# A change to a kernel

A Trainium2 kernel in Tile. Each change is traced through the code before it is run; then its result is given, and at the end why.

## The inputs

From the reference program:

~~~python
D_MODEL = 1024
BATCH = 1
SEQ = 256
DEPTH = 2
CTX_LEN = 256
GRID_W = 64
MLA_HEADS = 8
MLA_NOPE = 64
MLA_ROPE = 32
MLA_V = 64
MLA_QK = MLA_NOPE + MLA_ROPE
Q_LORA = 768
KV_LORA = 256
NA_HEADS = 8
NA_DIM = 64
NA_KH = 8
NA_KW = 16
D_FF = 4 * D_MODEL
N_BRANCH = 2
ROPE_BASE = 10000.0
ROPE_PAIRS = MLA_ROPE // 4
EPS = 1e-6
Q_BLOCK = 128
OFF_CQ = N_BRANCH * D_MODEL
OFF_CKV = OFF_CQ + Q_LORA
OFF_KR = OFF_CKV + KV_LORA
OFF_NA = OFF_KR + MLA_ROPE
IN_COLS = OFF_NA + 3 * NA_HEADS * NA_DIM
N_MIXERS = 4
F32 = jnp.float32
ML_HEADS = 4
ML_DK = 256
ML_DV = 512
ML_QK = ML_HEADS * ML_DK
ML_INNER = ML_HEADS * ML_DV
ML_CHUNK = 64
ML_SPLITS = (ML_QK, 2 * ML_QK, 2 * ML_QK + ML_INNER, 2 * ML_QK + 2 * ML_INNER, 2 * ML_QK + 3 * ML_INNER)
ML_PROJ = 2 * ML_QK + 3 * ML_INNER + 4 * ML_HEADS
AT_HEADS = 16
AT_KV_HEADS = 4
AT_GROUP = AT_HEADS // AT_KV_HEADS
AT_HEAD_DIM = 64
AT_WINDOW = 128
AT_BLOCK = 128
AT_Q = AT_HEADS * AT_HEAD_DIM
AT_KV = AT_KV_HEADS * AT_HEAD_DIM
def setup_inputs(seed=0):
    out = dict(first_inputs(seed))
    for name, value in second_inputs(seed + 1).items():
        if name != "x":
            out[name + "_2"] = value
    return out
def setup_inputs(seed=0):
    import zlib
    import numpy as np
    out = dict(_drawn_inputs(seed))
    spreads = {}
    factors = {'g_attn': 3.339,
     'g_qa': 8.0,
     'g_kva': 3.419,
     'g_mla_q': 8.0,
     'g_mla_k': 8.0,
     'g_na_q': 8.0,
     'g_na_k': 8.0,
     'rpb': 8.0,
     'ctx_2': 3.052,
     'ada_b_2': 8.0,
     'norm_g_2': 8.0,
     'ml_head_g_2': 8.0,
     'at_q_g_2': 8.0,
     'at_k_g_2': 8.0,
     'at_sink_2': 8.0}
    for name, (base, spread) in spreads.items():
        noise = np.random.default_rng([zlib.crc32(name.encode()), seed]).standard_normal(out[name].shape)
        drawn = base * np.exp(spread * noise) if base else spread * noise
        out[name] = __import__('jax').numpy.asarray(drawn.astype(out[name].dtype))
    for name, factor in factors.items():
        out[name] = (out[name] * factor).astype(out[name].dtype)
    return out
~~~

## The kernel

This version passes the check below. Parts that the changes do not touch are left out, as marked.

~~~python
import numpy as np
import concourse.bass as bass
import concourse.tile as tile
from concourse import mybir
F32 = mybir.dt.float32
F32R = mybir.dt.float32r
I32 = mybir.dt.int32
AF = mybir.ActivationFunctionType
ALU = mybir.AluOpType
AX = mybir.AxisListType
P = 128
D = 1024
S = 256
T = 512
# ... lines 15 to 17 left out
OFF_CQ, OFF_CKV, OFF_KR, OFF_NA, IN_COLS = 2048, 2816, 3072, 3104, 4640
CTX, LAT = slice(0, 256), slice(256, 512)
# ... lines 20 to 29 left out
NPV = _n
# ... lines 31 to 35 left out
NRW = _n
# ... lines 37 to 42 left out
NCS = _n
# ... lines 44 to 67 left out
def pack(inp):
    a = {k: np.asarray(v) for k, v in inp.items()}
    col = lambda v: np.ascontiguousarray(v.reshape(-1, P).T)
    pv = np.zeros((P, NPV), np.float32)
# ... lines 72 to 87 left out
    rw = np.zeros((1, NRW), np.float32)
    for l in range(2):
        rw[0, slice(*RW[f"mla_q{l}"])] = a["g_mla_q"][l]
        rw[0, slice(*RW[f"mla_k{l}"])] = a["g_mla_k"][l]
    rw[0, slice(*RW["at_q"])] = a["at_q_g_2"][0]
    rw[0, slice(*RW["at_k"])] = a["at_k_g_2"][0]
    rw[0, slice(*RW["sink"])] = a["at_sink_2"][0]
    rpb = np.zeros((2, 8, 15, 127), np.float32)
    rpb[..., 48:79] = a["rpb"]
    cv = np.stack([a["c"][0], a["c_ctx"], a["c_2"][0], a["c_ctx_2"]])
    return {
# ... lines 99 to 104 stand in the diff
        "w_na_o": a["w_na_o"], "w_out": a["w_out"], "w_ff1": a["w_ff1"], "w_ff2": a["w_ff2"],
# ... lines 106 to 112 stand in the diff
        self.per, self.width = per, width
        self.t = [k.sb.tile([P, 2, per, width], F32R, tag=tag, name="hl") for _ in range((n + per - 1) // per)]
    def ap(self, which, i, cs=slice(None), rows=slice(None)):
        return self.t[i // self.per][rows, which, i % self.per, cs]
class Kernel:
    def __init__(self, tc, i, out, stage=99, dbg=None):
        self.tc, self.nc, self.i, self.out, self.stage, self.dbg = tc, tc.nc, i, out, stage, dbg
    def mark(self, name):
        if getattr(self, "marks", None) is not None:
            self.marks.append((self.nc.next_id(), name))
    def t2(self, shape=None):
        return self.sb.tile(shape or [P, 512], F32, tag="t2", name="t2")
# ... lines 125 to 131 stand in the diff
        v.tensor_scalar(x, src, scale, EPS, ALU.mult, ALU.add)
        v.tensor_scalar(y.bitcast(I32), x.bitcast(I32), -0.5, RSQRT_SEED, ALU.mult, ALU.add)
        v.tensor_scalar(x, x, -0.5, None, ALU.mult)
        for _ in range(3):
            v.tensor_tensor(t, y, y, ALU.mult)
            v.tensor_tensor(t, t, x, ALU.mult)
            v.scalar_tensor_tensor(y, t, 1.5, y, ALU.add, ALU.mult)
        return y
    def split(self, src, hi, lo):
        self.nc.scalar.copy(hi, src)
        self.nc.vector.tensor_tensor(lo, src, hi.bitcast(F32), ALU.subtract)
    def split_scaled(self, src, scale, hi, lo):
        self.nc.scalar.activation(hi, src, AF.Copy if isinstance(scale, float) else AF.Identity, scale=scale)
        self.nc.vector.scalar_tensor_tensor(lo, src, scale, hi.bitcast(F32), ALU.mult, ALU.subtract)
    def mm3(self, ps, a, b, first, last):
        mm = self.nc.tensor.matmul
        mm(ps, a[0], b[0], start=first, stop=False)
        mm(ps, a[0], b[1], start=False, stop=False)
        mm(ps, a[1], b[0], start=False, stop=last)
    def wchunk(self, w, r0, nk, c0, cw):
        n = nk * cw
        raw = self.sb.tile([P, 1024], F32, tag="raw", name="raw")
        rv = raw[:, :n].rearrange("p (k c) -> p k c", k=nk)
        self.nc.sync.dma_start(rv, w[r0:r0 + nk * P, c0:c0 + cw].rearrange("(k p) n -> p k n", p=P))
        wt = self.sb.tile([P, 2, 1024], F32R, tag="w", name="w")
# ... lines 157 to 159 left out
    def fm_linear(self, w, r0, kt, c0, nc_, x, cs, consume):
        n = cs.stop - cs.start
        for c in range(0, nc_, 256):
            cw = min(256, nc_ - c)
            nm = (cw + P - 1) // P
            ps = [self.psum() for _ in range(nm)]
            for kc in range(0, kt, 4):
                ch = self.wchunk(w, r0 + kc * P, 4, c0 + c, cw)
                for kk in range(4):
                    k = kc + kk
                    for m in range(nm):
                        ms = slice(m * P, min(cw, m * P + P))
                        pr = ps[m][:ms.stop - ms.start, :n]
                        self.mm3(pr, (ch[:, 0, kk, ms], ch[:, 1, kk, ms]), (x.ap(0, k, cs), x.ap(1, k, cs)),
                                 k == 0, k == kt - 1)
            for m in range(nm):
                consume(c // P + m, ps[m][:min(P, cw - m * P), :n])
    def tm_linear(self, w, r0, kt, c0, cw, x, toks, consume):
        ps = {j: self.psum() for j in toks}
        nk = min(kt, 1024 // cw)
        for kc in range(0, kt, nk):
            ch = self.wchunk(w, r0 + kc * P, nk, c0, cw)
            for j in toks:
                js = slice(j * P, j * P + P)
                for kk in range(nk):
                    k = kc + kk
                    self.mm3(ps[j][:, :cw], (x.ap(0, k, js), x.ap(1, k, js)), (ch[:, 0, kk], ch[:, 1, kk]),
                             k == 0, k == kt - 1)
        for j in toks:
            consume(j, ps[j][:, :cw])
    def ada_setup(self, name, v0):
        t = self.sb.tile([P, 2, D], F32, tag="cbc", name="cbc", bufs=1)
# ... lines 192 to 208 stand in the diff
    def gain(self, mod, v, piece, g):
        a = self.small(8)
        self.nc.vector.scalar_tensor_tensor(a, mod[:, v, piece * 8:piece * 8 + 8], 1.0, g, ALU.add, ALU.mult)
        return a
    def tick(self):
        self.tick_acc += self.tick_rate
        while self.tick_acc >= 1 and self.jobs:
            self.tick_acc -= 1
            self.jobs.pop(0)()
# ... lines 218 to 220 left out
    def pvs(self, name, a=0, b=None):
        lo, hi = PV[name]
        return self.pv[:, lo + a:(hi if b is None else lo + b)]
    def rws(self, name):
        return self.rw[:, slice(*RW[name])]
    def cs(self, name):
        return self.cst[:, slice(*CS[name])]
    def token_rstd(self, acc, ntok, scale):
        ps = self.psum()
# ... lines 230 to 232 left out
    def feature_rstd(self, acc, ntok, scale):
        r = self.token_rstd(acc, ntok, scale)
        dg = self.t2()
        for j in range(ntok):
            self.nc.vector.tensor_scalar(dg[:, j * P:(j + 1) * P], self.cs("ident"), r[:, j:j + 1], None, ALU.mult)
        rb = self.psum()
        self.nc.tensor.matmul(rb[:, :ntok * P], self.ones, dg[:, :ntok * P], start=True, stop=True)
        return rb
    def norm(self, x, a, sh, h, cs):
        v = self.nc.vector
        acc = self.t2()
        for k in range(0, 8, 2):
# ... lines 245 to 247 left out
            else:
                sq = self.t2()
                self.nc.scalar.activation(sq, xs, AF.Square)
                v.tensor_tensor(acc, acc, sq, ALU.add)
        v.tensor_tensor(acc[:, :256], acc[:, :256], acc[:, 256:], ALU.add)
        rb = self.feature_rstd(acc, 2, 1.0 / D)
        rbb = rb[:, :256].rearrange("p (o t) -> p o t", o=1).to_broadcast([P, 2, 256])
        for k in range(0, 8, 2):
            t = self.t2()
            tv = t.rearrange("p (k t) -> p k t", k=2)
            v.tensor_tensor(tv, x[:, k:k + 2, :], rbb, ALU.mult)
            for e in range(2):
# ... lines 260 to 281 stand in the diff
            v.tensor_tensor(t3, t3, g.rearrange("p (o d) -> p o d", o=1).to_broadcast([P, groups, d]), ALU.mult)
    def rope(self, x1, x2, cos, sin, shape):
        v = self.nc.vector
        n = int(np.prod(shape[1:]))
        fix = lambda tt: tt[:, :n].rearrange("p (a b c) -> p a b c", a=shape[1], b=shape[2])
        ta, tb = self.t2(), self.t2()
        a, b, c, d = fix(ta), fix(ta[:, 256:]), fix(tb), fix(tb[:, 256:])
        v.tensor_tensor(a, x1, cos, ALU.mult)
        v.tensor_tensor(b, x2, sin, ALU.mult)
        v.tensor_tensor(c, x1, sin, ALU.mult)
# ... lines 292 to 294 left out
    def softmax_t(self, score, nk, pt, q0, bias=None, sink=None):
# ... lines 296 to 312 left out
        tp = self.psum("T")
        kt = nk // P
        for k in range(kt):
            nc.tensor.transpose(tp[:, k * P:(k + 1) * P], p[:, k * P:(k + 1) * P], self.cs("ident"))
        tv = tp[:, :nk].rearrange("p (k q) -> p k q", k=kt)
        self.split(tv, pt[:, 0, :kt, q0:q0 + P], pt[:, 1, :kt, q0:q0 + P])
    def new_pt(self):
        return self.sb.tile([P, 2, 4, 256], F32R, tag="s8", name="pt")
# ... lines 321 to 324 left out
    def block1(self, l, x, streams):
        nc, v = self.nc, self.nc.vector
        both = 0 in streams
        toksq = [0, 1, 2, 3] if both else [2, 3]
        nq = len(toksq)
        csq = slice(0, 512) if both else LAT
        mod = self.mod1[l]
        w_in = self.i["w_in"][l]
# ... lines 333 to 335 left out
        for st, cs in ((0, CTX), (1, LAT)):
# ... lines 337 to 341 left out
        def compressed(c0, n, gname, cs):
            hl = HL(self, n, 512)
            acc = self.t2()
            w = cs.stop - cs.start
            def consume(m, ps):
                if m == 0:
                    nc.scalar.activation(acc[:, :w], ps, AF.Square)
                else:
                    sq = self.t2()
                    nc.scalar.activation(sq[:, :w], ps, AF.Square)
                    v.tensor_tensor(acc[:, :w], acc[:, :w], sq[:, :w], ALU.add)
                self.split_scaled(ps, self.pvs(gname, m, m + 1), hl.ap(0, m, cs), hl.ap(1, m, cs))
            self.fm_linear(w_in, 0, 8, c0, n * P, h, cs, consume)
            return hl, self.token_rstd(acc, w // P, 1.0 / (n * P))
        self.mark(f"b1.{l}.ckvq")
        ckv, rk = compressed(OFF_CKV, 2, f"g_kva{l}", slice(0, 512))
        kr = self.sb.tile([P, 4, 32], F32, tag="kr", name="kr")
        ps = self.psum()
        ch = self.wchunk(w_in, 0, 8, OFF_KR, 32)
        for k in range(8):
# ... lines 362 to 368 stand in the diff
        cq, rq = compressed(OFF_CQ, 6, f"g_qa{l}", csq)
        self.mark(f"b1.{l}.uqkv")
        qa, ka, mv = [], [], []
        for hf in range(2):
            ka_ = self.sb.tile([P, 4, 4, 96], F32, tag="tm", name="tm")
            mv_ = HL(self, 4, 256, per=4)
            def consume_kv(j, ps, ka_=ka_, mv_=mv_):
                pv = ps.rearrange("p (h e) -> p h e", h=4)
                nc.scalar.activation(ka_[:, j, :, 0:64], pv[:, :, 0:64], AF.Copy, scale=rk[:, j:j + 1])
# ... lines 378 to 385 left out
            qa_ = self.sb.tile([P, nq, 4, 96], F32, tag="tm", name="tm")
# ... lines 387 to 400 left out
        self.mark(f"b1.{l}.mla")
        scale = 1.0 / float(np.sqrt(96.0))
        y_mla = HL(self, 4, 512)
        groups = ([(0, [0, 1], 2, CTX)] if both else []) + [(1, [2, 3], 4, LAT)]
        for pair in range(4):
            pts = {}
            for e in range(2):
                hd = pair * 2 + e
                hf, hh = divmod(hd, 4)
# ... lines 410 to 416 stand in the diff
                    self.split_scaled(tp[:96, :n], sc, dst[:96, 0, :n], dst[:96, 1, :n])
                for gi, toks, kt, cs in groups:
                    pt = self.new_pt()
                    for qi, j in enumerate(toks):
                        qs = slice(toksq.index(j) * P, toksq.index(j) * P + P)
                        def score(s, kt_=kt_, qt_=qt_, qs=qs, kt=kt):
                            n = kt * P
                            self.mm3(s, (qt_[:96, 0, qs], qt_[:96, 1, qs]), (kt_[:96, 0, :n], kt_[:96, 1, :n]),
                                     True, True)
                        self.softmax_t(score, kt * P, pt, qi * P)
                    pts[gi] = pt
                    self.head_out(mv[hf], slice((hd % 4 // 2) * P, (hd % 4 // 2) * P + P), pt, kt, e, y_mla, pair, cs)
        if self.stage == 3:
# ... lines 430 to 455 stand in the diff
                        qs = slice(toksq.index(j) * P, toksq.index(j) * P + P)
                        def score(s, kt_=kt_, qt_=qt_, qs=qs, n=kt * P):
                            nc.tensor.matmul(s, qt_[:, qs], kt_[:, 0, :n], start=True, stop=False)
                            nc.tensor.matmul(s, qt_[:, qs], kt_[:, 1, :n], start=False, stop=True)
                        self.softmax_t(score, kt * P, pt, qi * P,
                                       bias=(LAT, bias[:, qi, :]) if gi == 1 else None)
                    self.head_out(vt, slice((hh // 2) * P, (hh // 2) * P + P), pt, kt, hd % 2, y_na, hd // 2, cs)
# ... lines 463 to 491 stand in the diff
        self.mark(f"b1.{l}.mlp")
        h2 = HL(self, 8, 512)
        for st, cs in ((0, CTX), (1, LAT)):
            if st in streams:
                self.norm(x[st], self.gain(mod, vec[st], 4, self.pvs(f"g_mlp{l}")), mod[:, vec[st], 24:32], h2, cs)
        for g in range(4):
            hid = HL(self, 8, 512)
            def consume(m, ps):
                r, r2 = self.t2(), self.t2()
                nc.scalar.activation(r[:, :n], ps, AF.Relu)
                v.tensor_tensor(r2[:, :n], r[:, :n], r[:, :n], ALU.mult)
                self.split(r2[:, :n], hid.ap(0, m, csq), hid.ap(1, m, csq))
            self.fm_linear(self.i["w_ff1"][l], 0, 8, g * D, D, h2, csq, consume)
            self.fm_linear(self.i["w_ff2"][l], g * D, 8, 0, D, hid, csq,
                           self.residual(x, mod, 5, streams, csq, vec))
    def residual(self, x, mod, piece, streams, cs, vec):
        def consume(m, ps):
            for st in streams:
                o = (0 if st == 0 else 256) - cs.start
                xs = x[st][:, m, :]
                self.nc.vector.scalar_tensor_tensor(xs, ps[:, o:o + 256], mod[:, vec[st], piece * 8 + m:piece * 8 + m + 1],
# ... lines 513 to 527 stand in the diff
            nc.scalar.activation(t[:, :n], tp[:, :n], AF.Copy if isinstance(g, float) else AF.Identity, scale=g)
            lo = t[64:128, :n]
            nc.vector.scalar_tensor_tensor(lo, tp[64:128, :n], g if isinstance(g, float) else g[64:128], lo.bitcast(F32), ALU.mult, ALU.subtract)
        else:
            t = self.sb.tile([P, 2, 512], F32R, tag="kq", name="kq")
            self.split_scaled(tp[:, :n], g, t[:, 0, :n], t[:, 1, :n])
        return t
    def na_bias(self, l, hd):
        t = self.sb.tile([P, 2, 256], F32, tag="bias", name="bias")
        sk = self.skew[l]
        for r in range(4):
            qt, r2 = divmod(r, 2)
            src = bass.AP(sk.tensor, sk.offset + ((hd * 15 + 7 - r) * 64) * 127 + 63, [[126, 64], [64 * 127, 4], [1, 64]])
            self.nc.sync.dma_start(t[r2 * 64:r2 * 64 + 64, qt, :].rearrange("p (i j) -> p i j", i=4), src)
        tv = t.rearrange("p q (i j) -> p (q i) j", i=4)
# ... lines 543 to 546 left out
        t = self.sb.tile([P, 8, 256], F32, tag="s8", name="x")
        self.nc.sync.dma_start(t, self.i[name].rearrange("(k p) t -> p k t", p=P))
        return t
    def mlstm(self, x):
# ... lines 551 to 555 left out
        for st, cs in ((0, CTX), (1, LAT)):
            self.norm(x[st], self.gain(mod, vec[st], 1, self.pvs("norm_g0")), mod[:, vec[st], 0:8], h, cs)
        self.mark(f"ml.gates")
        exm, negm, bias = self.mlstm_gates(h)
# ... lines 560 to 562 left out
        for hd in range(4):
            self.mark(f"ml.proj{hd}")
            q, k, vt = HL(self, 2, 512), HL(self, 2, 512), HL(self, 4, 512)
# ... lines 566 to 569 left out
            self.tm_linear(w, 0, 8, 2048 + hd * 512, 512, h, range(4), lambda j, ps: self.split(
                ps, vt.ap(0, j), vt.ap(1, j)))
            self.mark(f"ml.mix{hd}")
            sd = [self.sb.tile([P, 1536], F32, tag="tm", name="tm") for _ in range(2)]
            nmb, emb = [], []
            for d in range(2):
                a = self.t2()
                nc.sync.dma_start(a, negm[d, hd:hd + 1, :].to_broadcast([P, 512]))
                b = self.t2()
# ... lines 579 to 585 stand in the diff
                ts = slice(off[s], 512)
                for kk in range(2):
                    ss_ = slice(s * P, s * P + P)
                    self.mm3(sp[:, :n], (k.ap(0, kk, ss_), k.ap(1, kk, ss_)), (q.ap(0, kk, ts), q.ap(1, kk, ts)),
                             kk == 0, kk == 1)
                for d in range(2):
                    od = order[d]
                    tgt = od[od.index(s):]
                    dec = self.t2()
                    for t_ in tgt:
                        src = nmb[d][:, t_ * P:(t_ + 1) * P]
                        if t_ == s:
                            mk = self.sb.tile([P, P], F32, tag="mk", name="mk")
                            v.tensor_tensor(mk, src, self.cs("tri_f" if d == 0 else "tri_b"), ALU.add)
                            src = mk
                        nc.scalar.activation(dec[:, t_ * P:(t_ + 1) * P], src, AF.Exp,
                                             bias=bias[:, self.pairs[d, s, t_], hd:hd + 1])
# ... lines 603 to 606 left out
            for d in range(2):
                od = order[d]
                for t_ in range(4):
                    srcs = od[:od.index(t_) + 1]
                    for n_, s in enumerate(srcs):
                        c = base[s] - off[s]
                        nc.tensor.matmul(den[d][:, t_ * P:(t_ + 1) * P], self.ones, sd[d][:, c + t_ * P:c + t_ * P + P],
                                         start=n_ == 0, stop=n_ == len(srcs) - 1)
                r = emb[d]
                ad = self.t2()
# ... lines 617 to 623 stand in the diff
                for d in range(2):
                    for lo_, hi_ in runs(sorted(tg[d])):
                        sl = slice(c + lo_ * P, c + hi_ * P)
                        v.tensor_tensor(sd[d][:, sl], sd[d][:, sl], emb[d][:, lo_ * P:hi_ * P], ALU.mult)
                both = sorted(set(tg[0]) & set(tg[1]))
                only1 = sorted(set(tg[1]) - set(tg[0]))
                for lo_, hi_ in runs(both):
                    sl = slice(c + lo_ * P, c + hi_ * P)
                    v.tensor_tensor(sd[0][:, sl], sd[0][:, sl], sd[1][:, sl], ALU.add)
# ... lines 633 to 638 left out
            ht = self.sb.tile([P, 4, 512], F32, tag="s8", name="ht")
            acc = self.t2()
            for m in range(4):
                ps = self.psum()
                ms = slice(m * P, m * P + P)
                for s in range(4):
                    o, n = (0, 512) if s < 2 else (512, 256)
                    self.mm3(ps[:, off[s]:512], (vt.ap(0, s, ms), vt.ap(1, s, ms)),
                             (wt[s % 2][:, 0, o:o + n], wt[s % 2][:, 1, o:o + n]), s == 0, s == 3)
                nc.scalar.copy(ht[:, m], ps)
                if m == 0:
                    nc.scalar.activation(acc, ps, AF.Square)
                else:
# ... lines 652 to 677 stand in the diff
        nc, v = self.nc, self.nc.vector
# ... lines 679 to 685 stand in the diff
        wt = self.sb.tile([P, 2, 1024], F32R, tag="w", name="w")
        gf = g.rearrange("p k c -> p (k c)")
        self.split(gf, wt[:, 0], wt[:, 1])
        wv = wt.rearrange("p h (k c) -> p h k c", k=8)
        ps = self.psum()
        for k in range(8):
            self.mm3(ps, (wv[:, 0, k], wv[:, 1, k]), (h.ap(0, k), h.ap(1, k)), k == 0, k == 7)
        gr = self.t2()
        nc.scalar.activation(gr, ps, AF.Identity, bias=self.pvs("gate_b"))
        ga, gb = (self.sb.tile([4, 4, 512], F32, tag="s8", name="gt") for _ in range(2))
# ... lines 696 to 721 left out
        for d in range(2):
# ... lines 723 to 726 left out
            const = self.sb.tile([4, 8], F32, tag="cst4", name="cst4")
# ... lines 728 to 734 left out
            for si, s in enumerate(od):
                row = self.t2()
# ... lines 737 to 749 left out
        bias = self.sb.tile([P, npair, 4], F32, tag="mlb", name="mlb", bufs=1)
        nc.scalar.copy(bias.rearrange("p a b -> p (a b)"), bps[:, :npair * 4])
        return exm, negm, bias
    def attn(self, x):
        nc, v = self.nc, self.nc.vector
        w = self.i["at_w_in"]
        mod = self.mod2[1]
        vec = {0: 1, 1: 0}
        h = HL(self, 8, 512)
# ... lines 759 to 783 stand in the diff
        zs = self.sb.tile([P, 8, 256], F32, tag="s8", name="zs")
        y = HL(self, 8, 256, per=4)
        def consume_z(m, ps):
            s = self.t2()
            nc.scalar.activation(s[:, :256], ps, AF.Sigmoid)
# ... lines 789 to 800 stand in the diff
                hd = hf * 4 + hh
                qt_ = self.stacked(q_, range(2), hh, 0.125, True)
                pt = self.new_pt()
                for qi in range(2):
                    def score(s, qs=slice(qi * P, qi * P + P)):
                        nc.tensor.matmul(s, qt_[:, qs], kt_[:, 0, :], start=True, stop=False)
                        nc.tensor.matmul(s, qt_[:, qs], kt_[:, 1, :], start=False, stop=True)
                    far = slice(384, 512) if qi == 0 else slice(256, 384)
                    tri = self.cs("tri_b" if qi == 0 else "tri_f")
# ... lines 810 to 816 stand in the diff
                v.tensor_tensor(o[rows, :256], ps[rows, :256], zs[rows, hd // 2, :], ALU.mult)
                self.split(o[rows, :256], y.ap(0, hd // 2, rows=rows), y.ap(1, hd // 2, rows=rows))
        self.mark(f"at.out")
        self.fm_linear(self.i["at_w_out"], 0, 8, 0, D, y, slice(0, 256), lambda m, ps: v.scalar_tensor_tensor(
            x[1][:, m], ps, mod[:, 0, 16 + m:17 + m], x[1][:, m], ALU.mult, ALU.add))
    def run(self):
        tc, nc = self.tc, self.nc
        with (
            tc.tile_pool(name="one", bufs=1) as one,
            tc.tile_pool(name="dr", bufs=1, space=bass.MemoryType.DRAM) as dr,
            SbPool(tc) as sb,
            tc.tile_pool(name="ps", bufs=1, space=bass.MemoryType.PSUM) as ps,
        ):
            self.sb, self.ps, self.dr = sb, ps, dr
            self.pv = one.tile([P, NPV], F32, name="pv")
            self.rw = one.tile([P, NRW], F32, name="rw")
            self.cst = one.tile([P, NCS], F32, name="cst")
            self.ones = one.tile([P, P], F32, name="ones")
            self.mod1 = [one.tile([P, 2, 48], F32, name=f"mod1{l}") for l in range(2)]
            self.mod2 = [one.tile([P, 2, 24], F32, name=f"mod2{l}") for l in range(2)]
            self.naq = []
            nc.sync.dma_start(self.pv, self.i["pv"])
            nc.sync.dma_start(self.cst, self.i["cst"])
            nc.vector.memset(self.ones, 1.0)
            self.jobs, self.tick_rate, self.tick_acc = [], 0.0, 0.0
# ... lines 842 to 848 stand in the diff
            for l in range(2):
# ... lines 850 to 867 stand in the diff
                self.ada_bias(self.mod1[1], self.pvs("b_ada1"), slice(0, 48), (0,))
                self.ada_bias(self.mod1[1], self.pvs("b_ada1"), slice(0, 16), (1,))
                self.c2 = self.ada_setup("b2", 2)
            J.append(bias1)
            r = self.block1(0, x, (0, 1))
            if self.stage <= 4:
                return self.dump(r)
            if self.stage <= 6:
# ... lines 876 to 900 left out
    def dump(self, r):
        nc = self.nc
        if isinstance(r, HL):
            for i, t in enumerate(r.t):
                nc.sync.dma_start(self.dbg[i], t.bitcast(F32).rearrange("p a b c -> p (a b c)"))
def runs(blocks):
    out = []
    for b in blocks:
        if out and out[-1][1] == b:
            out[-1][1] = b + 1
        else:
# ... lines 912 to 919 stand in the diff
        self.p = self.cm.__enter__()
        return self
    def __exit__(self, *a):
        return self.cm.__exit__(*a)
    def tile(self, shape, dt, tag, name, bufs=None):
        b = self.BUFS[tag]
        return self.p.tile(shape, dt, tag=tag, name=name, bufs=b)
# ... lines 927 to 940 left out
~~~

## The check

Each version is built for the chip and then run in the instruction-level simulator with its race detector on. The run must end, and the outputs must be finite and agree with the reference within bounds. A version can fail by a data race, a semaphore race, a deadlock, NaN or inf, wrong values, a read of memory that it has not written, or a refusal by the build. The simulator fills memory that was never written with NaN and refuses most reads of bytes that still belong to an earlier tile. Tile gives a tile its slot at its first write; tiles of one tag take their slots in the order in which the code first writes them, while other ready work may be reordered; a deadlock over slots is found when the kernel is built.

## Change 1, to the kernel above

~~~diff
--- before.py
+++ after.py
@@ -99,6 +99,8 @@
         "xT": np.ascontiguousarray(a["x"][0].T), "ctxT": np.ascontiguousarray(a["ctx"][0].T),
         "ctx2T": np.ascontiguousarray(a["ctx_2"][0].T), "cv": cv, "pv": pv, "rw": rw, "rpb": rpb,
         "cst": constants(),
+        "cT": np.ascontiguousarray(np.stack([a["c"][0], a["c_ctx"]], -1).reshape(8, P, 2).transpose(1, 0, 2)),
+        "ada1s": np.ascontiguousarray(a["w_ada"][0, :, :D]),
         "ada1": np.ascontiguousarray(a["w_ada"].transpose(0, 2, 1)),
         "ada2": np.ascontiguousarray(a["ada_w_2"].transpose(0, 2, 1)),
         "w_in": a["w_in"], "w_uq": a["w_uq"], "w_ukv": a["w_ukv"], "w_mla_o": a["w_mla_o"],
@@ -106,7 +108,7 @@
         "ml_w_in": a["ml_w_in_2"][0], "ml_w_out": a["ml_w_out_2"][0],
         "at_w_in": a["at_w_in_2"][0], "at_w_out": a["at_w_out_2"][0],
     }
-INPUTS = ["xT", "ctxT", "ctx2T", "cv", "pv", "rw", "rpb", "cst", "ada1", "ada2", "w_in", "w_uq", "w_ukv", "w_mla_o",
+INPUTS = ["xT", "ctxT", "ctx2T", "cv", "pv", "rw", "rpb", "cst", "cT", "ada1s", "ada1", "ada2", "w_in", "w_uq", "w_ukv", "w_mla_o",
           "w_na_o", "w_out", "w_ff1", "w_ff2", "ml_w_in", "ml_w_out", "at_w_in", "at_w_out"]
 class HL:
     def __init__(self, k, n, width, per=2, tag="s8"):
@@ -125,7 +127,7 @@
     def small(self, n):
         return self.sb.tile([P, n], F32, tag="sm", name="sm")
     def psum(self, tag="mm"):
-        return self.ps.tile([P, 512], F32, tag=tag, name=tag, bufs={"mm": 4, "S": 2, "T": 1, "V": 1}[tag])
+        return self.ps.tile([P, 512], F32, tag=tag, name=tag, bufs={"mm": 4, "S": 2, "T": 2}[tag])
     def newton(self, src, n, scale):
         v = self.nc.vector
         x, y, t = self.small(n), self.small(n), self.small(n)
@@ -192,17 +194,39 @@
         src = self.i["cv"][v0:v0 + 2, :]
         self.nc.sync.dma_start(t, bass.AP(src.tensor, src.offset, [[0, P], [D, 2], [1, D]]))
         for v in range(2):
-            s = self.sb.tile([P, D], F32, tag="t4", name="t4")
-            self.nc.scalar.activation(s, t[:, v], AF.Sigmoid)
-            self.nc.vector.tensor_tensor(t[:, v], t[:, v], s, ALU.mult)
+            for e in range(2):
+                s, u = self.t2(), t[:, v, e * 512:(e + 1) * 512]
+                self.nc.scalar.activation(s, u, AF.Sigmoid)
+                self.nc.vector.tensor_tensor(u, u, s, ALU.mult)
         return t
     def ada_block(self, w, cbc, mod, blk, vecs):
-        raw = self.sb.tile([P, D], F32, tag="raw", name="raw")
+        raw = self.sb.tile([P, D], F32, tag="araw", name="araw")
         self.nc.sync.dma_start(raw, w[blk * P:(blk + 1) * P, :])
         for v in vecs:
-            junk = self.sb.tile([P, D], F32, tag="t4", name="t4")
+            junk = self.sb.tile([P, D], mybir.dt.bfloat16, tag="t2", name="junk")
             self.nc.vector.scalar_tensor_tensor(junk, raw, 1.0, cbc[:, v], ALU.mult, ALU.mult,
                                                 accum_out=mod[:, v, blk:blk + 1])
+    def shift_on_pe(self):
+        nc = self.nc
+        ct = self.sb.tile([P, 8, 2], F32, tag="ct", name="ct")
+        st = self.sb.tile([P, 8, 2], F32, tag="ct", name="ct")
+        nc.sync.dma_start(ct, self.i["cT"])
+        nc.scalar.activation(st, ct, AF.Sigmoid)
+        nc.vector.tensor_tensor(ct, ct, st, ALU.mult)
+        ps = [self.psum(), self.psum()]
+        for k in range(8):
+            raw = self.sb.tile([P, 1024], F32, tag="raw", name="raw")
+            nc.sync.dma_start(raw, self.i["ada1s"][k * P:(k + 1) * P, :])
+            for e in range(2):
+                nc.tensor.matmul(ps[e][:2], ct[:, k], raw[:, e * 512:(e + 1) * 512], start=k == 0, stop=k == 7)
+        tp = self.psum()
+        for e in range(2):
+            row = self.t2()
+            nc.scalar.copy(row[:2], ps[e][:2])
+            for b in range(4):
+                nc.tensor.transpose(tp[:, (e * 4 + b) * 2:(e * 4 + b) * 2 + 2], row[:2, b * P:(b + 1) * P],
+                                    self.cs("ident")[:2, :2])
+        nc.vector.tensor_copy(self.mod1[0][:, :, 0:8], tp[:, :16].rearrange("p (b v) -> p v b", v=2))
     def ada_bias(self, mod, bias, sl, vecs):
         for v in vecs:
             self.nc.vector.tensor_tensor(mod[:, v, sl], mod[:, v, sl], bias[:, sl], ALU.add)
@@ -260,22 +284,24 @@
                 v.tensor_scalar(tv[:, e], tv[:, e], a[:, k + e:k + e + 1], sh[:, k + e:k + e + 1], ALU.mult, ALU.add)
             tile_ = h.t[k // 2]
             self.split(tv, tile_[:, 0, :, cs], tile_[:, 1, :, cs])
-    def double(self, t):
-        u = t.rearrange("p j h e d -> p (j h) e d")
-        self.nc.scalar.copy(u[:, :, 1], u[:, :, 0])
-    def tm_rms(self, t, g):
+    def tm_rstd(self, t):
         v = self.nc.vector
         groups, d = t.shape[1:]
         ss = self.small(groups)
-        step = 1024 // d
+        step = 512 // d
         while groups % step:
             step -= 1
         for a in range(0, groups, step):
-            sq = self.sb.tile([P, D], F32, tag="t4", name="t4")
+            sq = self.t2()
             sv = sq[:, :step * d].rearrange("p (g d) -> p g d", d=d)
             self.nc.scalar.activation(sv, t[:, a:a + step], AF.Square)
             v.tensor_reduce(ss[:, a:a + step], sv, AX.X, ALU.add)
         r = self.newton(ss, groups, 1.0 / d)
+        return r
+    def tm_rms(self, t, g):
+        v = self.nc.vector
+        groups, d = t.shape[1:]
+        r = self.tm_rstd(t)
         t3 = t
         v.tensor_tensor(t3, t3, r.rearrange("p (g o) -> p g o", o=1).to_broadcast([P, groups, d]), ALU.mult)
         if g is not None:
@@ -362,7 +388,7 @@
             self.mm3(ps[:32], (ch[:, 0, k], ch[:, 1, k]), (h.ap(0, k), h.ap(1, k)), k == 0, k == 7)
         krf = self.t2()
         nc.scalar.copy(krf[:32], ps[:32])
-        pt_ = self.psum("T")
+        pt_ = self.psum()
         for j in range(4):
             nc.tensor.transpose(pt_[:, j * 32:(j + 1) * 32], krf[:32, j * P:(j + 1) * P], self.cs("ident")[:32, :32])
         nc.scalar.copy(kr.rearrange("p j d -> p (j d)"), pt_[:, :128])
@@ -410,7 +436,7 @@
                 kt_ = self.sb.tile([P, 2, 512], F32R, tag="kq", name="kq")
                 qt_ = self.sb.tile([P, 2, 512], F32R, tag="kq", name="kq")
                 for src, dst, js, sc in ((ka[hf], kt_, range(4), 1.0), (qa[hf], qt_, range(nq), scale)):
-                    tp = self.psum("T")
+                    tp = self.psum()
                     for j in js:
                         nc.tensor.transpose(tp[:96, j * P:(j + 1) * P], src[:, j, hh, :], self.cs("ident"))
                     n = len(js) * P
@@ -430,26 +456,32 @@
             return y_mla
         self.mark(f"b1.{l}.na")
         y_na = HL(self, 4, 512)
+        na = []
         for hf in range(2):
-            q_ = self.sb.tile([P, nq, 4, 2, 64], F32, tag="s8", name="tm")
-            k_ = self.sb.tile([P, 4, 4, 2, 64], F32, tag="s8", name="tm")
+            c0 = OFF_NA + hf * 256
             vt = HL(self, 4, 256, per=4)
-            c0 = OFF_NA + hf * 256
-            heads = lambda ps: ps.rearrange("p (h d) -> p h d", d=64)
-            self.tm_linear(w_in, 0, 8, c0 + 512, 256, h, range(4),
-                           lambda j, ps, k_=k_: nc.scalar.copy(k_[:, j, :, 0], heads(ps)))
-            self.tm_linear(w_in, 0, 8, c0, 256, h, toksq,
-                           lambda j, ps, q_=q_: nc.scalar.copy(q_[:, toksq.index(j), :, 0], heads(ps)))
             self.tm_linear(w_in, 0, 8, c0 + 1024, 256, h, range(4),
                            lambda j, ps, vt=vt: self.split(ps, vt.ap(0, j), vt.ap(1, j)))
-            for t in (k_, q_):
-                self.tm_rms(t.rearrange("p j h e d -> p (j h) e d")[:, :, 0], None)
-                self.double(t)
+            na.append([vt])
+        for hf in range(2):
+            c0 = OFF_NA + hf * 256
+            k_ = self.sb.tile([P, 4, 4, 64], F32, tag="tm", name="tm")
+            q_ = self.sb.tile([P, nq, 4, 64], F32, tag="tm", name="tm")
+            flat = lambda t: t.rearrange("p h d -> p (h d)")
+            self.tm_linear(w_in, 0, 8, c0 + 512, 256, h, range(4),
+                           lambda j, ps, k_=k_: nc.scalar.copy(flat(k_[:, j]), ps))
+            self.tm_linear(w_in, 0, 8, c0, 256, h, toksq,
+                           lambda j, ps, q_=q_: nc.scalar.copy(flat(q_[:, toksq.index(j)]), ps))
+            rk_, rq_ = (self.tm_rstd(t.rearrange("p j h d -> p (j h) d")) for t in (k_, q_))
+            na[hf] = (q_, k_, na[hf][0], rq_, rk_)
+        self.mark(f"b1.{l}.naat")
+        for hf in range(2):
+            q_, k_, vt, rq_, rk_ = na[hf]
             for hh in range(4):
                 hd = hf * 4 + hh
                 bias = self.na_bias(l, hd)
-                kt_, qt_ = self.stacked(k_, range(4), hh, self.pvs(f"na_k{l}"), False), \
-                    self.stacked(q_, range(nq), hh, self.naq[l], True)
+                kt_, qt_ = self.stacked(k_, range(4), hh, self.pvs(f"na_k{l}"), False, rk_), \
+                    self.stacked(q_, range(nq), hh, self.naq[l], True, rq_)
                 for gi, toks, kt, cs in groups:
                     pt = self.new_pt()
                     for qi, j in enumerate(toks):
@@ -463,29 +495,30 @@
         if self.stage == 4:
             return y_na
         self.mark(f"b1.{l}.merge")
+        n = csq.stop - csq.start
+        y1 = [self.sb.tile([P, 4, 512], F32, tag="s8", name="y1") for _ in range(2)]
+        y = None
+        for which, wo, yin in ((0, "w_mla_o", y_mla), (1, "w_na_o", y_na)):
+            if which:
+                y = HL(self, 8, 512)
+            for mp in range(4):
+                sig = {}
+                def gate(m, ps):
+                    sig[m] = self.sb.tile([P, 512], F32, tag="sig", name="sig")
+                    nc.scalar.activation(sig[m][:, :n], ps, AF.Sigmoid)
+                def product(m, ps):
+                    mm = mp * 2 + m
+                    a, b = sig[m][:, :n], y1[mm // 4][:, mm % 4, :n]
+                    if which == 0:
+                        v.tensor_tensor(b, ps, a, ALU.mult)
+                    else:
+                        v.tensor_tensor(a, ps, a, ALU.mult)
+                        v.tensor_tensor(a, a, b, ALU.add)
+                        self.split(a, y.ap(0, mm, csq), y.ap(1, mm, csq))
+                self.fm_linear(w_in, 0, 8, which * D + mp * 256, 256, h, csq, gate)
+                self.fm_linear(self.i[wo][l], 0, 4, mp * 256, 256, yin, csq, product)
         if both:
             x[0], x[1] = self.load_x("ctxT"), self.load_x("xT")
-        y = HL(self, 8, 512)
-        n = csq.stop - csq.start
-        for mp in range(4):
-            sig = {}
-            def gate(which):
-                def consume(m, ps):
-                    s = self.t2()
-                    nc.scalar.activation(s[:, :n], ps, AF.Sigmoid)
-                    sig[which, m] = s
-                return consume
-            for which in range(2):
-                self.fm_linear(w_in, 0, 8, which * D + mp * 256, 256, h, csq, gate(which))
-            def first(m, ps):
-                v.tensor_tensor(sig[0, m][:, :n], ps, sig[0, m][:, :n], ALU.mult)
-            def second(m, ps):
-                a, b = sig[0, m][:, :n], sig[1, m][:, :n]
-                v.tensor_tensor(b, ps, b, ALU.mult)
-                v.tensor_tensor(a, a, b, ALU.add)
-                self.split(a, y.ap(0, mp * 2 + m, csq), y.ap(1, mp * 2 + m, csq))
-            self.fm_linear(self.i["w_mla_o"][l], 0, 4, mp * 256, 256, y_mla, csq, first)
-            self.fm_linear(self.i["w_na_o"][l], 0, 4, mp * 256, 256, y_na, csq, second)
         self.fm_linear(self.i["w_out"][l], 0, 8, 0, D, y, csq, self.residual(x, mod, 2, streams, csq, vec))
         if self.stage == 5:
             return
@@ -513,15 +546,24 @@
                                                     xs, ALU.mult, ALU.add)
         return consume
     def head_out(self, vt, vcols, pt, kt, e, y, pair, cs):
-        ps = self.psum("V")
+        ps = self.psum("T")
         self.pv_mm(ps[:, :256], vt, vcols, pt, kt)
         rows = slice(e * 64, e * 64 + 64)
         self.split(ps[rows, :256], y.ap(0, pair, cs, rows), y.ap(1, pair, cs, rows))
-    def stacked(self, src, js, hh, g, is_q):
+    def stacked(self, src, js, hh, g, is_q, r=None):
         nc = self.nc
-        tp = self.psum("T")
+        tp = self.psum()
+        nj = len(js)
+        two = self.t2()
+        tv = two[:, :nj * P].rearrange("p (j e d) -> p j e d", j=nj, e=2)
+        sv = src[:, :, hh].rearrange("p j (e d) -> p j e d", e=1).to_broadcast([P, nj, 2, 64])
+        if r is None:
+            nc.scalar.copy(tv, sv)
+        else:
+            rv = r.rearrange("p (j h e d) -> p j h e d", h=4, e=1, d=1)[:, :, hh].to_broadcast([P, nj, 2, 64])
+            nc.vector.tensor_tensor(tv, sv, rv, ALU.mult)
         for j in js:
-            nc.tensor.transpose(tp[:, j * P:(j + 1) * P], src[:, j, hh].rearrange("p e d -> p (e d)"), self.cs("ident"))
+            nc.tensor.transpose(tp[:, j * P:(j + 1) * P], two[:, j * P:(j + 1) * P], self.cs("ident"))
         n = len(js) * P
         if is_q:
             t = self.sb.tile([P, 512], F32R, tag="qs", name="qs")
@@ -579,7 +621,7 @@
                 nc.sync.dma_start(b, exm[d, hd:hd + 1, :].to_broadcast([P, 512]))
                 nmb.append(a)
                 emb.append(b)
-            den = [self.psum("V"), self.psum("T")]
+            den = [self.psum("T"), self.psum("T")]
             for s in range(4):
                 sp = self.psum("S")
                 n = 512 - off[s]
@@ -617,7 +659,7 @@
                 nc.scalar.activation(ad, den[d], AF.Abs)
                 v.tensor_tensor(r, ad, r, ALU.max)
                 v.reciprocal(r, r)
-            wt = [self.sb.tile([P, 2, 768], F32R, tag="s8", name="wt") for _ in range(2)]
+            wt = [self.sb.tile([P, 2, 768], F32R, tag="tm", name="wt") for _ in range(2)]
             for s in range(4):
                 c = base[s] - off[s]
                 tg = [order[d][order[d].index(s):] for d in range(2)]
@@ -652,26 +694,25 @@
                     sq = self.t2()
                     nc.scalar.activation(sq, ps, AF.Square)
                     v.tensor_tensor(acc, acc, sq, ALU.add)
-            rb = self.feature_rstd(acc, 4, 1.0 / 512)
-            for m in range(4):
-                v.scalar_tensor_tensor(ht[:, m], ht[:, m], self.pvs("head_g", hd * 4 + m, hd * 4 + m + 1), rb,
-                                       ALU.mult, ALU.mult)
-            if self.dbg is not None and self.stage == 21:
-                nc.sync.dma_start(self.dbg[hd], ht)
-            self.mark(f"ml.out{hd}")
+            self.mark(f"ml.oz{hd}")
+            gg = self.sb.tile([P, 4, 512], F32, tag="s8", name="gg")
             def gate_o(m, ps):
-                s = self.t2()
-                nc.scalar.activation(s, ps, AF.Sigmoid)
-                v.tensor_tensor(ht[:, m], ht[:, m], s, ALU.mult)
-            y = HL(self, 4, 512)
+                nc.scalar.activation(gg[:, m], ps, AF.Sigmoid)
             def gate_z(m, ps):
-                s = self.t2()
+                s = self.sb.tile([P, 512], F32, tag="sig", name="sig")
                 nc.scalar.activation(s, ps, AF.Sigmoid)
                 v.tensor_tensor(s, ps, s, ALU.mult)
-                v.tensor_tensor(s, s, ht[:, m], ALU.mult)
-                self.split(s, y.ap(0, m), y.ap(1, m))
+                v.tensor_tensor(gg[:, m], gg[:, m], s, ALU.mult)
             self.fm_linear(w, 0, 8, 4096 + hd * 512, 512, h, slice(0, 512), gate_o)
             self.fm_linear(w, 0, 8, 6144 + hd * 512, 512, h, slice(0, 512), gate_z)
+            self.mark(f"ml.out{hd}")
+            rb = self.feature_rstd(acc, 4, 1.0 / 512)
+            y = HL(self, 4, 512)
+            for m in range(4):
+                hm = ht[:, m]
+                v.scalar_tensor_tensor(hm, hm, self.pvs("head_g", hd * 4 + m, hd * 4 + m + 1), rb, ALU.mult, ALU.mult)
+                v.tensor_tensor(hm, hm, gg[:, m], ALU.mult)
+                self.split(hm, y.ap(0, m), y.ap(1, m))
             self.fm_linear(self.i["ml_w_out"], hd * 512, 4, 0, D, y, slice(0, 512),
                            self.residual(x, mod, 2, (0, 1), slice(0, 512), vec))
     def mlstm_gates(self, h):
@@ -679,7 +720,7 @@
         raw = self.sb.tile([P, 1024], F32, tag="raw", name="raw")
         nc.sync.dma_start(raw[:, :128].rearrange("p (k c) -> p k c", k=8),
                           self.i["ml_w_in"][:, 8192:8208].rearrange("(k p) n -> p k n", p=P))
-        g = self.sb.tile([P, 8, P], F32, tag="t4", name="t4")
+        g = self.sb.tile([P, 8, P], F32, tag="raw", name="raw")
         nc.vector.memset(g, 0.0)
         nc.vector.tensor_copy(g.rearrange("p k (g c) -> p k g c", g=4)[:, :, :, 0:4],
                               raw[:, :128].rearrange("p (k g c) -> p k g c", k=8, g=4))
@@ -759,25 +800,24 @@
         for st, cs in ((0, CTX), (1, LAT)):
             self.norm(x[st], self.gain(mod, vec[st], 1, self.pvs("norm_g1")), mod[:, vec[st], 0:8], h, cs)
         self.mark(f"at.kv")
-        k_ = self.sb.tile([P, 4, 4, 2, 64], F32, tag="s8", name="tm")
+        k_ = self.sb.tile([P, 4, 4, 64], F32, tag="tm", name="tm")
         vt = HL(self, 4, 512)
-        heads = lambda ps: ps.rearrange("p (h d) -> p h d", d=64)
-        self.tm_linear(w, 0, 8, 1024, 256, h, range(4), lambda j, ps: nc.scalar.copy(k_[:, j, :, 0], heads(ps)))
+        flat = lambda t: t.rearrange("p h d -> p (h d)")
+        self.tm_linear(w, 0, 8, 1024, 256, h, range(4), lambda j, ps: nc.scalar.copy(flat(k_[:, j]), ps))
         def consume_v(j, ps):
             for e in range(2):
                 o = lambda wh: vt.ap(wh, j).rearrange("p (g e d) -> p g e d", g=4, e=2)[:, :, e, :]
                 self.split(ps.rearrange("p (g d) -> p g d", g=4), o(0), o(1))
         self.tm_linear(w, 0, 8, 1280, 256, h, range(4), consume_v)
-        self.tm_rms(k_.rearrange("p j h e d -> p (j h) e d")[:, :, 0], self.rws("at_k"))
+        self.tm_rms(k_.rearrange("p j h d -> p (j h) d"), self.rws("at_k"))
         def rope(t, j, jl, nh):
-            r = t[:, j, :, 0].rearrange("p h (b c) -> p h b c", b=2)
+            r = t[:, j].rearrange("p h (b c) -> p h b c", b=2)
             tab = lambda nme: self.cs(nme)[:, jl * 32:jl * 32 + 32].rearrange("p (o c) -> p o c", o=1).to_broadcast(
                 [P, nh, 32]).rearrange("p h (a c) -> p h a c", a=2)
             self.rope(r[:, :, 0].rearrange("p h (a c) -> p h a c", a=2), r[:, :, 1].rearrange("p h (a c) -> p h a c", a=2),
                       tab("acos"), tab("asin"), [P, nh, 2, 16])
         for jl in range(2):
             rope(k_, 2 + jl, jl, 4)
-        self.double(k_)
         sink = self.rws("sink")
         nsink = self.sb.tile([P, 16], F32, tag="nsink", name="nsink", bufs=1)
         v.tensor_scalar(nsink, sink, -1.0, None, ALU.mult)
@@ -789,12 +829,11 @@
             v.tensor_tensor(zs[:, m], ps, s[:, :256], ALU.mult)
         for hf in range(4):
             self.mark(f"at.{hf}")
-            q_ = self.sb.tile([P, 2, 4, 2, 64], F32, tag="tm", name="tm")
-            self.tm_linear(w, 0, 8, hf * 256, 256, h, (2, 3), lambda j, ps: nc.scalar.copy(q_[:, j - 2, :, 0], heads(ps)))
-            self.tm_rms(q_.rearrange("p j h e d -> p (j h) e d")[:, :, 0], self.rws("at_q"))
+            q_ = self.sb.tile([P, 2, 4, 64], F32, tag="tm", name="tm")
+            self.tm_linear(w, 0, 8, hf * 256, 256, h, (2, 3), lambda j, ps, q_=q_: nc.scalar.copy(flat(q_[:, j - 2]), ps))
+            self.tm_rms(q_.rearrange("p j h d -> p (j h) d"), self.rws("at_q"))
             for jl in range(2):
                 rope(q_, jl, jl, 4)
-            self.double(q_)
             self.fm_linear(w, 0, 8, 1536 + hf * 256, 256, h, LAT, lambda m, ps: consume_z(hf * 2 + m, ps))
             kt_ = self.stacked(k_, range(4), hf, 1.0, False)
             for hh in range(4):
@@ -810,7 +849,7 @@
                     self.softmax_t(score, 512, pt, qi * P, bias=(far, tri),
                                    sink=(nsink[:, hd:hd + 1], sink[:, hd:hd + 1]))
                 e = hd % 2
-                ps = self.psum("V")
+                ps = self.psum("T")
                 self.pv_mm(ps[:, :256], vt, slice(hf * P, hf * P + P), pt, 4)
                 rows = slice(e * 64, e * 64 + 64)
                 o = self.t2()
@@ -842,7 +881,8 @@
             self.mark("start")
             cbc = self.ada_setup("b1", 0)
             x = {0: self.load_x("ctxT"), 1: self.load_x("xT")}
-            for blk in range(16):
+            self.shift_on_pe()
+            for blk in range(8, 16):
                 self.ada_block(self.i["ada1"][0], cbc, self.mod1[0], blk, (0, 1))
             self.ada_bias(self.mod1[0], self.pvs("b_ada0"), slice(0, 16), (0, 1))
             nc.sync.dma_start(self.rw, self.i["rw"].to_broadcast([P, NRW]))
@@ -850,18 +890,21 @@
                 t = one.tile([P, 1], F32, name=f"naq{l}")
                 nc.vector.tensor_scalar(t, self.pvs(f"na_q{l}"), 0.125, None, ALU.mult)
                 self.naq.append(t)
-            self.skew = []
-            for l in range(2):
-                t = dr.tile([120, 64, 127], F32, name=f"skew{l}")
+            self.skew = [dr.tile([120, 64, 127], F32, name=f"skew{l}") for l in range(2)]
+            J = self.jobs
+            def skew(l, a):
                 src = self.i["rpb"][l]
-                nc.sync.dma_start(t, bass.AP(src.tensor, src.offset, [[127, 120], [0, 64], [1, 127]]))
-                self.skew.append(t)
-            J = self.jobs
+                nc.sync.dma_start(self.skew[l][a:a + 15], bass.AP(src.tensor, src.offset + a * 127,
+                                                                 [[127, 15], [0, 64], [1, 127]]))
+            for a in range(0, 120, 15):
+                J.append(lambda a=a: skew(0, a))
             for blk in range(16, 48):
                 J.append(lambda blk=blk: self.ada_block(self.i["ada1"][0], cbc, self.mod1[0], blk, (0, 1)))
             J.append(lambda: self.ada_bias(self.mod1[0], self.pvs("b_ada0"), slice(16, 48), (0, 1)))
             self.tick_rate = 0.8
             for blk in range(48):
+                if blk % 6 == 0:
+                    J.append(lambda blk=blk: skew(1, blk // 6 * 15))
                 vv = (0, 1) if blk < 16 else (0,)
                 J.append(lambda blk=blk, vv=vv: self.ada_block(self.i["ada1"][1], cbc, self.mod1[1], blk, vv))
             def bias1():
@@ -912,8 +955,8 @@
             out.append([b, b + 1])
     return [tuple(r) for r in out]
 class SbPool:
-    BUFS = {"s8": 13, "w": 3, "raw": 3, "t2": 6, "t4": 1, "tm": 4, "kq": 3, "qs": 2, "sm": 24, "kr": 1, "bias": 2,
-            "cbc": 1, "mk": 2, "cst4": 2, "mlb": 1, "nsink": 1}
+    BUFS = {"s8": 13, "w": 3, "raw": 3, "t2": 6, "tm": 4, "kq": 3, "qs": 2, "sm": 24, "kr": 1, "bias": 2,
+            "araw": 1, "sig": 2, "ct": 2, "cbc": 1, "mk": 2, "cst4": 2, "mlb": 1, "nsink": 1}
     def __init__(self, tc):
         self.cm = tc.tile_pool(name="sb", bufs=1)
     def __enter__(self):
~~~

### Trace

1. The diff in order.
- `pack`/`INPUTS`: new `cT` [128,8,2] and `ada1s` [1024,1024].
- `psum`: tags mm 4, S 2, T 2; "V" goes.
- `ada_setup`, `ada_block`: `t4` becomes `t2`; `junk` is bf16; new tag `araw`.
- `shift_on_pe`: new matmuls, transposes and a copy into `mod1[0][:, :, 0:8]`.
- `tm_rstd` split from `tm_rms`; `double` removed.
- kr and MLA transposes use "mm".
- NA: values first, then k and q in `tm`; the normalisation moves into `stacked`.
- Merge: `y1` (s8), `sig`, later `y` and later x loads.
- mLSTM: `den` on T,T; `wt` in `tm`; gates into `gg`; `g` in `raw`.
- Attention: undoubled k and q.
- `run`: blocks 8..15 on Vector, skew copies become jobs.
- `BUFS`: `t4` out; `araw`, `sig`, `ct` in.

2. `cT`: `stack(..., -1).reshape(8, P, 2).transpose(1, 0, 2)` gives `ct[p,k,v] = c_v[128k+p]`. `raw` for k holds rows 128k..128k+127 of `w_ada[0][:, :D]`, so the contraction index agrees. k=0 starts and k=7 stops each of two groups, in two separate mm tiles. Output `ps[e][:2]` is 2x512, one bank. Transpose (e=1,b=3) takes `row[:2, 384:512]` to columns 14,15 of `tp`. The copy reads `"p (b v) -> p v b"`, so block 7 lands in column 7. Transposes share a bank but none accumulates; by the Trainium skill's PSUM page a cleared bit leaves data in place. Vector order v follows `cv`: c, c_ctx. `mod1[0]` columns 0..7 come from here and 8..15 from the loop, before `ada_bias(... slice(0, 16) ...)`. Correct.

3. `junk`: bf16 [128,1024] is 2048 bytes, a `t2` slot exactly. It is never read. The used result is `accum_out=mod[:, v, blk:blk + 1]`, still F32. Could the narrow main output count as low-precision accumulation? The accumulated operand is F32, and the skill's Vector page gives fp32 compute internally. No printed line makes the accumulator narrow, though the builder's test itself is not visible.

4. PSUM: 4+2+2 = 8 banks. mLSTM holds both T tiles as `den` until `AF.Abs`; no T request is printed between their first writes and that read. In attention, softmax's `tp` and the head output take turns. `shift_on_pe` holds three of four mm tiles. `stacked` takes one mm tile and reads it out at once. No cycle arises.

5. `stacked`: for k, `src[:, :, hh]` is [128,4,64], broadcast to [128,4,2,64]; `tv` covers 512 columns. `r` is [128,16], ordered (j h), and `rv[:, :, hh]` is [128,4,1,1], broadcast likewise. At l=1, q has nq=2: `r` has 8 columns and `tv` 256. The product is the normalised head twice over, which `tm_rms` plus `double` formerly gave. Attention passes r=None after `tm_rms` and rope. `tm_rstd`: d=64, step 8, two trips; d=96, step 5 falls to 4, 384 columns. All fit `t2`.

6. `tm` has 4 slots. NA holds k and q for two halves, 4, after the four MLA tiles die; MLA does not need NA. mLSTM holds two `sd` and two `wt`, 4, and 2x768 = 1536 = the `sd` size. The next head's `sd` waits only for earlier reads. `rk_`, `rq_` occupy four of 24 `sm` slots across the head loop; slots come from a free pool, so holding them does not block a ring.

7. `s8` has 13 slots. Merge, which=0: h 4, y_mla 2, y_na 2, y1 2 = 10, plus a live x at l=1, 11. which=1: y_mla is dead, and y adds 4, so h 4 + y_na 2 + y1 2 + y 4 = 12, or 13 with x[1]. If y took slots while y_mla lived the count would be 15, but its first write is in `product` with which=1, after every y_mla read. At l=0 the reloads of x follow the last product, when h, y_na and y1 die. `sig` needs two per mp, and both are consumed by `product` before the next pair. mLSTM late: x 2, h 4, ht, gg, y 2, vt 2 = 12 at most.

8. `t2`, six slots: mLSTM holds nmb 2 and emb 2; `dec` is a fifth. Later `acc` is held through the gates, which now use `gg` and `sig`; `dg` follows. No hold waits on a seventh tile.

9. Jobs: are skew and modulation written before being read? Where `tick` is called is left out; one call per `wchunk` is assumed. Skew 0 is the first 8 jobs: at 0.8, ten chunks. Before `na_bias` there are ckv 2, kr 1, cq 6, low-rank products about 8, NA 12: 29. In time. The modulation bias is job 8+32+1 = 41, at chunk 52 (41.6). Merge ends at 29+24 = 53, and the first `w_out` residual runs after chunk 55. It fits by three chunks. Next come 48+8+1 = 57 jobs, 98 in all, due before block 1 of l=1. Block 0 has 53+8+64 = 125 chunks, room for 100 jobs at 0.8. That fits too, and the skew 1 pieces are among the 98.

10. Skew slices: rows a..a+14 from offset a*127, with eight jobs covering 120 rows. The destination is a DRAM tile as before, and `na_bias` is issued after them, so the tracked read waits.

11. Space: tagged tiles in bytes: s8 106496, w 24576, raw 12288, t2 12288, tm 24576, kq 12288, qs 4096, bias 4096, cbc 8192, araw 4096, sig 4096, sm 1536, kr 512, mk 1024, ct 128, others about 450: near 220,740. The `one` pool adds ones 512, mods 1152, rw 2112 and the constants, whose NPV and NCS are left out; about 7 KiB. Before the change the tagged sum already passed 208 KiB, so the limit in force is above that figure; against 229,376 the new total fits narrowly. Growth is 4224 bytes. The sum cannot be closed exactly.

12. `g` now shares `raw` with the gate weights: two of three slots, same 4096 bytes. `wv` takes `w` as before. Every removed "V" and `double` in printed lines has its replacement; unprinted lines are not judged.

13. Forecast: the riskiest new access is the modulation read at the first residual, closed by job 41 falling at chunk 52 of 55. What remains is the narrow space total and the bf16 `junk` beside an F32 accumulator; neither is shown to fail. A pass is expected, with a build refusal the likeliest alternative.

Verdict before the run: it passes the check (chance of passing: 71 in 100).

### Result

The version passed the check.

## Why change 1 passed

A near version produced NaN or inf:

~~~text
NonfiniteError: skew0_203 has 16384 nan elements, 100%
~~~

From that version to this one:

~~~diff
--- before.py
+++ after.py
@@ -897,7 +897,7 @@
                 nc.sync.dma_start(self.skew[l][a:a + 15], bass.AP(src.tensor, src.offset + a * 127,
                                                                  [[127, 15], [0, 64], [1, 127]]))
+            for a in range(0, 120, 15):
+                J.append(lambda a=a: skew(0, a))
             for blk in range(16, 48):
-                if blk % 4 == 0:
-                    J.append(lambda blk=blk: skew(0, (blk - 16) // 4 * 15))
                 J.append(lambda blk=blk: self.ada_block(self.i["ada1"][0], cbc, self.mod1[0], blk, (0, 1)))
             J.append(lambda: self.ada_bias(self.mod1[0], self.pvs("b_ada0"), slice(16, 48), (0, 1)))
~~~

The easiest place to break is the bias table. `na_bias` reads `self.skew[l]` for each head, and the change turns each layer's single up-front DMA into jobs of 15 rows, one head each. The reads get no data that the code has not yet issued, so the rows must be queued early enough.

The lines that keep it right are `for a in range(0, 120, 15):` with `J.append(lambda a=a: skew(0, a))`, ahead of the modulation blocks. At `self.tick_rate = 0.8`, eight jobs are issued by chunk 10, assuming one `tick` per `wchunk`. The first `na_bias` comes after about 29 chunks (2+1+6+8+12).

The near version queued the same jobs under `if blk % 4 == 0`, one before every fourth block, so they stood at places 1, 6, ... 36. By chunk 29 only 23 jobs had been issued, and the eighth was due at chunk 45. Likely heads 5 to 7 were read unwritten. The message fits: 64*4*64 = 16384 elements is one `na_bias` DMA, and 100% of them are NaN in `skew0`. The rule comes from the check: never-written memory holds NaN. What a chip would read from the unwritten rows was not run.

The trace in hindsight. The forecast was right. Step 9 decided it: it put "the first 8 jobs: at 0.8, ten chunks" against 29 chunks before `na_bias`, which is the margin the near version lost. Step 10 added that the reads are issued after the writes.

Recounted: 2+1+6+8+12 = 29, 29+24 = 53, job 41 at chunk 52, 125 chunks giving room for 100 jobs against 98, growth 4224 bytes, and the `s8` and `t2` totals.

Step 9 rested on the left-out place where `tick` is called, and step 11 on the left-out NPV and NCS. The result settles the doubts over space and over the bf16 `junk` beside an F32 accumulator: the build accepted both. No second fault was named.

To carry over. When an up-front load becomes jobs issued at a fractional rate, count each job's place in the queue divided by the rate against the work issued before its first reader, because a read placed ahead of its write in code order finds unwritten memory.
